# Two transformer layers with attention, squared-ReLU MLP and per-layer embedding gates

A Trainium2 kernel in Tile, and a series of changes to it. Each change is traced through the code, then its result is given.

`Program` holds the kernel as a list of steps. A chunk step brings a weight block into one of 4 `raw` slots on the sync queue, Scalar rounds it to an F32R `hi` tile (6 slots), Vector forms the remainder `lo` (5 slots), and TensorE multiplies both with activations kept as hi and lo halves. Follow-up work lives in generators that move one stage per chunk in `advance`, and further when a step waits in `until`; a stage after a `yield "tensor"` reached in a chunk's `advance` is issued by `finish_tensor`, normally behind that chunk's matmuls. PSUM is split into a ring `mm` of four banks and a ring `at` of two bank pairs, and `four_banks()` alternates quads between them. Tile gives each tile its slot at its first write and makes every reader wait for the writers traced before it.

## The inputs

The reference program's inputs, by name, type and shape:

~~~text
x: float32 [1, 256, 2048]
p: float32 [2, 1, 256, 256]
a_w_in: float32 [1, 2048, 9216]
a_w_out: float32 [1, 1024, 2048]
b_w_qg: float32 [1, 2048, 2096]
b_w_out: float32 [1, 2048, 2048]
kv_norm_g: float32 [2048]
w_kv_shared: float32 [2048, 3072]
cmp_pe_k: float32 [32, 128]
cmp_w1_k: float32 [4096, 256]
cmp_w2_k: float32 [256, 128]
cmp_pe_v: float32 [32, 128]
cmp_w1_v: float32 [4096, 256]
cmp_w2_v: float32 [256, 128]
attn_norm_g: float32 [2, 2048]
mlp_norm_g: float32 [2, 2048]
mlp_w1: float32 [2, 2048, 8192]
mlp_w2: float32 [2, 8192, 2048]
ple_norm_g: float32 [2, 2048]
ple_w_gate: float32 [2, 2048, 2048]
ple_w_proj: float32 [2, 256, 2048]
final_norm_g: float32 [2048]
~~~

## The kernel

This version passes the check below. Parts that the changes do not touch are left out, as marked.

~~~python
import math
from contextlib import ExitStack
import numpy as np
import concourse.bass as bass
import concourse.tile as tile
from concourse import mybir
from concourse._compat import with_exitstack
F32 = mybir.dt.float32
F32R = mybir.dt.float32r
AF = mybir.ActivationFunctionType
ALU = mybir.AluOpType
P = 128
D = 2048
T = 256
KT = D // P
DH = 128
EPS = 1e-6
SCALE = DH ** -0.5
NEG = -1e30
TINY = 1e-20
HA = 8
NGA = 3
HB = 16
GB = 4
NFB = 4
CH = 1024
ROPE_SWAP = [(j + 16) % 32 for j in range(32)]
DMA_AHEAD = 7
SPLIT_AHEAD = 3
RAW_BUFS, HI_BUFS, LO_BUFS = 4, 6, 5
G_ATTN, G_MLP, G_PLE, G_KV, G_FIN = 0, 2, 4, 6, 7
def f32(ap):
    return ap.bitcast(F32)
class Program:
    def __init__(self):
        self.steps, self.active, self.waiting, self.after = [], [], [], []
    def op(self, fn):
        self.steps.append((None, fn))
    def chunk(self, src, fn):
        self.steps.append((src, fn))
    def collect(self, fn):
        kept, self.steps = self.steps, []
        fn()
        got, self.steps = self.steps, kept
        return got
    def advance(self):
        started, self.waiting = self.waiting, []
        going = []
        for g in self.active + started:
            try:
                (self.after if next(g) == "tensor" else going).append(g)
            except StopIteration:
                pass
        self.active = going
    def finish_tensor(self):
        after, self.after = self.after, []
        for g in after:
            self.begin(g)
    def until(self, cond):
        for _ in range(100):
            if cond():
                return
            self.advance()
            self.finish_tensor()
        raise RuntimeError("a step waits for what no earlier step makes")
    def begin(self, g):
        try:
            next(g)
            self.active.append(g)
        except StopIteration:
            pass
    def run(self, load, copy, sub):
        srcs = [s for s, _ in self.steps if s is not None]
        raw, hi, lo = {}, {}, {}
        loaded = at = copied = subbed = 0
        for src, fn in self.steps:
            if src is None:
                g = fn()
                if g is not None:
                    self.begin(g)
                continue
            starting = at < KT // 2
            if starting:
                self.advance()
            ahead = max(0, min(SPLIT_AHEAD, at - KT // 2 + 2))
            while loaded < len(srcs) and loaded <= at + DMA_AHEAD:
                if loaded >= RAW_BUFS and loaded - RAW_BUFS >= subbed:
                    break
                raw[loaded] = load(loaded, srcs[loaded])
                loaded += 1
            while copied < loaded and copied <= at + ahead + (ahead > 0):
                hi[copied] = copy(copied, raw[copied])
                copied += 1
            while subbed < copied and subbed <= at + ahead:
                lo[subbed] = sub(subbed, raw.pop(subbed), hi[subbed])
                subbed += 1
            if not starting:
                self.advance()
            self.waiting += fn(hi.pop(at), lo.pop(at)) or []
            self.finish_tensor()
            at += 1
        self.until(lambda: not self.active and not self.waiting)
@with_exitstack
def kernel_body(ctx: ExitStack, tc: tile.TileContext, a: dict, out: bass.AP):
# ... lines 105 to 107 left out
    const = ctx.enter_context(tc.tile_pool(name="const", bufs=1))
    xpool = ctx.enter_context(tc.tile_pool(name="x", bufs=1))
    stat = ctx.enter_context(tc.tile_pool(name="stat", bufs=2))
    tmp = ctx.enter_context(tc.tile_pool(name="tmp", bufs=2))
    xap = ctx.enter_context(tc.tile_pool(name="xa", bufs=KT))
    wpool = ctx.enter_context(tc.tile_pool(name="w", bufs=4))
    pspool = ctx.enter_context(tc.tile_pool(name="ps", bufs=1, space=bass.MemoryType.PSUM))
    cur = {}
    def open_pool(key):
        es = ExitStack()
        cur[key] = es.enter_context(tc.tile_pool(name=key, reuse_waits="tile", bufs=1))
        cur[key + "/es"] = es
    def close_pool(key):
        cur.pop(key)
        cur.pop(key + "/es").close()
    def bank():
        return pspool.tile([P, 512], F32, tag="mm", name="mm", bufs=4)
    def banks2():
        return pspool.tile([P, 2, 512], F32, tag="at", name="at", bufs=2)
    gains = const.tile([P, 8, KT], F32, name="gains")
    nc.scalar.dma_start(gains, a["gains"])
    xp = [xpool.tile([P, 2 * T], F32, name=f"x{j}") for j in range(KT // 2)]
    x = [xp[k // 2][:, k % 2 * T:(k % 2 + 1) * T] for k in range(KT)]
    ones = const.tile([P, P], F32, name="ones")
    nc.vector.memset(ones, 1.0)
    ident = const.tile([P, P], F32, name="ident")
    ropeC = const.tile([32, T], F32, name="ropeC")
    ropeS = const.tile([32, T], F32, name="ropeS")
    pair = const.tile([P, 64], F32, name="pair")
    warm = const.tile([P, 1], F32, name="warm")
    nc.scalar.copy(warm, ones[:, :1])
    def load_x(j, half=None):
        c = slice(0, 2 * T) if half is None else slice(half * T, (half + 1) * T)
        nc.sync.dma_start(xp[j][:, c], a["xT"][:, j * 2 * T:(j + 1) * 2 * T][:, c])
    def load(n, src):
        t = wpool.tile([P, CH], F32, tag="raw", name="raw", bufs=RAW_BUFS)
        for c in pieces(n):
            nc.sync.dma_start(t[:, c], src[:, c])
        if n < KT // 2 - 1:
            load_x(n + 1)
        return t
    def pieces(n):
        return [slice(0, CH // 2), slice(CH // 2, CH)] if n == 0 else [slice(0, CH)]
    def copy(n, t):
        hi = wpool.tile([P, CH], F32R, tag="hi", name="whi", bufs=HI_BUFS)
        for c in pieces(n):
            nc.scalar.copy(hi[:, c], t[:, c])
        return hi
    def sub(n, t, hi):
        lo = wpool.tile([P, CH], F32R, tag="lo", name="wlo", bufs=LO_BUFS)
        for c in pieces(n):
            nc.vector.tensor_sub(lo[:, c], t[:, c], f32(hi)[:, c])
        return lo
    class Norm:
        def __init__(self):
            self.acc, self.n, self.done, self.r = None, 0, 0, None
        def square(self, k, eng=None):
            s = stat.tile([P, T], F32, tag="acc", name="acc") if self.n == 0 else \
                tmp.tile([P, T], F32, tag="sq", name="sq", bufs=3)
            if self.n == 0:
                self.acc = s
            if eng is None:
                nc.scalar.activation(s, x[k], AF.Square)
            else:
                eng.tensor_mul(s, x[k], x[k])
            self.n += 1
            return s
        def add(self, s, eng=None):
            if s is not self.acc:
                (eng or nc.vector).tensor_add(self.acc, self.acc, s)
            self.done += 1
        def column(self, parts):
            ps = banks2()[:, 0, :] if parity[0] else bank()
            for j in range(2):
                for i, p in enumerate(parts):
                    nc.tensor.matmul(ps[:, j:j + 1], p[:, j * P:(j + 1) * P], ones[:, :1],
                                     start=i == 0, stop=i == len(parts) - 1)
            return ps
        def root(self, ps):
            self.v, self.z = (stat.tile([P, 2], F32, tag=n, name=n) for n in ("sv", "sz"))
            nc.vector.tensor_scalar(self.v, ps[:, :2], 1.0 / D, EPS, op0=ALU.mult, op1=ALU.add)
            nc.scalar.activation(self.z, self.v, AF.Sqrt)
        def invert(self):
            v, z = self.v, self.z
            y, r = (stat.tile([P, 2], F32, tag=n, name=n) for n in ("sy", "col"))
            nc.vector.reciprocal(y, z)
            nc.vector.tensor_mul(z, y, y)
            nc.vector.scalar_tensor_tensor(z, z, -0.5, v, op0=ALU.mult, op1=ALU.mult)
            nc.vector.scalar_tensor_tensor(r, z, 1.5, y, op0=ALU.add, op1=ALU.mult)
            self.diag = stat.tile([P, T], F32, tag="diag", name="diag", bufs=1)
            for j in range(2):
                nc.vector.tensor_scalar_mul(self.diag[:, j * P:(j + 1) * P], ident, r[:, j:j + 1])
            self.col = r
        def spread(self, ps):
            nc.tensor.matmul(ps[:, 128:128 + T], ones, self.diag, start=True, stop=True)
            return ps[:, 128:128 + T]
        def factor(self, roped=False):
            while self.done < KT:
                yield
            yield "tensor"
            ps = self.column([self.acc])
            yield
            self.root(ps)
            yield
            self.invert()
            yield "tensor"
            rp = self.spread(ps)
            yield
            r = stat.tile([P, T], F32, tag="sr", name="sr", bufs=1)
            nc.scalar.copy(r, rp)
            if roped:
                yield
                self.rc = stat.tile([P, T], F32, tag="rc", name="rc", bufs=1)
                self.rs = stat.tile([32, T], F32, tag="rs", name="rs", bufs=1)
                nc.vector.tensor_mul(self.rs, r[:32, :], ropeS)
                nc.vector.tensor_copy(self.rc, r)
                nc.vector.tensor_mul(self.rc[:32, :], r[:32, :], ropeC)
            self.r = r
        @property
        def rb(self):
            return self.r
    def split_hi(k, gi):
        t = xap.tile([P, 2 * T], F32R, tag="xa", name="xa")
        nc.scalar.activation(t[:, :T], x[k], AF.Identity, scale=gains[:, gi, k:k + 1])
        return t
    def split_lo(t, k, gi):
        nc.vector.scalar_tensor_tensor(t[:, T:], x[k], gains[:, gi, k:k + 1], f32(t[:, :T]),
                                       op0=ALU.mult, op1=ALU.subtract)
    def split_x(k, gi, to):
        t = split_hi(k, gi)
        yield
        split_lo(t, k, gi)
        to[k] = t
    def renorm(k, gi, to, norm):
        t = split_hi(k, gi)
        s = norm.square(k)
        yield
        split_lo(t, k, gi)
        to[k] = t
        norm.add(s)
    def have(acts, k):
        prog.until(lambda: acts[k] is not None)
        return acts[k]
    def mm_tile(ps, hi, lo, col, rhs, first, last):
        nc.tensor.matmul(ps, hi[:, col:col + P], rhs, start=first, stop=False)
        nc.tensor.matmul(ps[:, :T], lo[:, col:col + P], rhs[:, :T], start=False, stop=last)
    def sum_halves(ps):
        s = tmp.tile([P, T], F32, tag="es", name="es", bufs=4)
        nc.scalar.copy(s, ps[:, :T])
        t = tmp.tile([P, T], F32, tag="et", name="et", bufs=7)
        nc.vector.tensor_add(t, ps[:, T:], s)
        return t
    parity = [0]
    def four_banks():
        parity[0] ^= 1
        if parity[0]:
            return [bank() for _ in range(4)]
        return [p[:, i, :] for p in (banks2(), banks2()) for i in range(2)]
    def delayed(g, n):
        for _ in range(n):
            yield
        yield from g
    def quad(src, nk, acts, done, hooks=None, single_ring=False, late=False):
        st = []
        for c in range(nk // 2):
            def step(hi, lo, c=c):
                if c == 0:
                    st.extend([bank() for _ in range(4)] if single_ring else four_banks())
# ... lines 276 to 285 left out
            for fn in (hooks or {}).get(c, ()):
                prog.op(fn)
    def single(src, acts, done, mid=(), ring=bank, one_half=False):
        st = []
        for c in range(2):
            def step(hi, lo, c=c):
                if c == 0:
                    st.append(ring())
                for i in range(8):
                    k = 8 * c + i
                    if one_half:
                        xg, ps = have(acts, k), st[0][:, :T]
                        wh, wl = hi[:, i * P:(i + 1) * P], lo[:, i * P:(i + 1) * P]
                        nc.tensor.matmul(ps, wh, xg[:, :T], start=k == 0, stop=False)
                        nc.tensor.matmul(ps, wh, xg[:, T:], start=False, stop=False)
                        nc.tensor.matmul(ps, wl, xg[:, :T], start=False, stop=k == KT - 1)
                        continue
                    mm_tile(st[0], hi, lo, i * P, have(acts, k), k == 0, k == KT - 1)
                return [done(st[0])] if c else []
            prog.chunk(src(c), step)
            if c == 0:
                for fn in mid:
                    prog.op(fn)
    def token_major(src, acts, done, hooks=None, ring=bank):
        st = []
        for c in range(KT // 2):
            def step(hi, lo, c=c):
                if c == 0:
                    if ring is bank:
                        st.extend([bank(), bank()])
                    else:
                        b = banks2()
                        st.extend([b[:, 0, :], b[:, 1, :]])
                for i in range(2):
                    k = 2 * c + i
                    xg = have(acts, k)
                    wh, wl = hi[:, i * 512:(i + 1) * 512], lo[:, i * 512:(i + 1) * 512]
                    for j in range(2):
                        xh, xl = xg[:, j * P:(j + 1) * P], xg[:, T + j * P:T + (j + 1) * P]
                        nc.tensor.matmul(st[j], xh, wh, start=k == 0, stop=False)
                        nc.tensor.matmul(st[j], xl, wh, start=False, stop=False)
                        nc.tensor.matmul(st[j], xh, wl, start=False, stop=k == KT - 1)
                return [done(j, st[j]) for j in range(2)] if c == KT // 2 - 1 else []
            prog.chunk(src(c), step)
            for fn in (hooks or {}).get(c, ()):
                prog.op(fn)
    def to_head(ps, norm, dst, roped, mark, late=0):
        t = sum_halves(ps)
        for _ in range(1 + late):
            yield
        while norm.r is None:
            yield
        if callable(dst):
            dst = dst()
        if not roped:
            nc.vector.tensor_mul(dst, t, norm.rb)
        else:
            sh = tmp.tile([32, T], F32, tag="rsh", name="rsh", bufs=2)
            nc.vector.stream_shuffle(sh, t[:32, :], ROPE_SWAP)
            nc.vector.tensor_mul(dst, t, norm.rc)
            nc.vector.tensor_mul(sh, sh, norm.rs)
            nc.vector.tensor_add(dst[:32, :], dst[:32, :], sh)
        mark()
    def split_to(dst, src):
        nc.scalar.copy(dst[:, :T], src)
        yield
        nc.vector.tensor_sub(dst[:, T:], src, f32(dst[:, :T]))
    def add_to_x(k, ps):
        nc.vector.tensor_add(x[k], ps[:, :T], x[k])
        nc.vector.tensor_add(x[k], ps[:, T:], x[k])
    def new_x():
        return [None] * KT
    def out_proj(src, nk, oT, gi, to, norm, hooks, single_ring):
        for q in range(4):
            def done(f, ps, q=q):
                add_to_x(4 * q + f, ps)
                yield
                yield from renorm(4 * q + f, gi, to, norm)
            quad(lambda c, q=q: src[q * (nk // 2) + c], nk, oT, done, hooks if q == 0 else None,
                 single_ring and q == 0, True)
            if q == 0 and single_ring:
                prog.op(lambda: parity.__setitem__(0, 1))
    def mlp(layer, xg, norm, to, norm2):
        for b in range(NFB):
            h = [None] * 16
            for q in range(4):
                def done(f, ps, q=q, h=h):
                    t = sum_halves(ps)
                    yield
                    while norm.r is None:
                        yield
                    nc.vector.scalar_tensor_tensor(t, t, 0.0, norm.rb, op0=ALU.max, op1=ALU.mult)
                    yield
                    nc.scalar.activation(t, t, AF.Square)
                    ht = cur["h"].tile([P, 2 * T], F32R, tag="h", name="h", bufs=20)
                    yield from split_to(ht, t)
                    h[4 * q + f] = ht
# ... lines 383 to 386 left out
                def done(f, ps, q=q, b=b):
                    k = 4 * q + f
                    add_to_x(k, ps)
                    if b == NFB - 1:
                        yield
                        yield from renorm(k, G_PLE + layer, to, norm2)
                base = layer * 128 + (b * 4 + q) * 8
                quad(lambda c, base=base: a["w2"][base + c], 16, h, done, late=True)
    def load_p(layer, to):
        for k in range(2):
            s = cur["h"].tile([P, T], F32, tag="ps", name="ps", bufs=2)
            nc.gpsimd.dma_start(s, a["pT"][layer][:, k * T:(k + 1) * T])
            t = cur["h"].tile([P, 2 * T], F32R, tag="pg", name="pg", bufs=2)
            yield
            yield from split_to(t, s)
            to[k] = t
    def ple(layer, pg, xg, norm, nxt, norm2, last):
        pj = [None] * KT
        def last_gate(ps):
            k = KT - 1
            prog.until(lambda: norm2.done == k)
            t = tmp.tile([P, T], F32, tag="et", name="et", bufs=7)
            nc.vector.tensor_mul(t, ps[:, :T], norm.rb)
# ... lines 410 to 413 left out
            s = norm2.square(k, nc.vector)
            col = norm2.column([norm2.acc, s])
            norm2.root(col)
            nc.scalar.activation(x[k], x[k], AF.Identity, scale=gains[:, G_FIN, k:k + 1])
            norm2.invert()
            r = norm2.spread(col)
            for i, (k0, n) in enumerate([(0, 1), (1, 1)] + [(2 * j, 2) for j in range(1, KT // 2)]):
                y = xp[k0 // 2][:, k0 % 2 * T:(k0 % 2 + n) * T]
                y3 = y.rearrange("p (n t) -> p n t", t=T)
                nc.vector.tensor_mul(y3, y3, r[:, None, :].to_broadcast([P, n, T]))
                (nc.sync, nc.scalar)[i % 2].dma_start(out[:, k0 * T:(k0 + n) * T], y)
            return
            yield
        def gate_done(k, ps):
            t = sum_halves(ps)
            for _ in range(k % 4 // 2):
                yield
            while norm.r is None:
                yield
            nc.vector.tensor_mul(t, t, norm.rb)
            yield
            nc.scalar.activation(t, t, AF.Sigmoid)
            yield
            nc.vector.tensor_mul(t, t, pj[k])
            nc.vector.tensor_add(x[k], x[k], t)
            yield
            if last or k < 12:
                s = norm2.square(k)
                if last:
                    nc.scalar.activation(x[k], x[k], AF.Identity, scale=gains[:, G_FIN, k:k + 1])
                yield
                norm2.add(s)
            else:
                yield from renorm(k, G_KV, nxt, norm2)
        for q in range(4):
            def proj_done(f, ps, q=q):
                s = tmp.tile([P, T], F32, tag="es", name="es", bufs=4)
                nc.scalar.copy(s, ps[:, :T])
                t = cur["h"].tile([P, T], F32, tag="pj", name="pj", bufs=8)
                nc.vector.tensor_add(t, ps[:, T:], s)
                pj[4 * q + f] = t
                return
                yield
            quad(lambda c, q=q: a["w_proj"][layer * 4 + q], 2, pg, proj_done)
            hooks = {4: [norm.factor]} if q == 0 else {}
            if q == 3 and not last:
                for c in range(6):
                    hooks[c] = [lambda k=k: split_x(k, G_KV, nxt) for k in (2 * c, 2 * c + 1)]
            if q == 3 and last:
                for f in range(4):
                    single(lambda c, f=f: a["w_gl"][2 * f + c], xg,
                           (lambda ps, k=12 + f: gate_done(k, ps)) if f < 3 else last_gate,
                           ring=lambda: banks2()[:, 0, :], one_half=f == 3)
            else:
                quad(lambda c, q=q: a["w_gate"][layer * 32 + q * 8 + c], KT, xg,
                     lambda f, ps, q=q: gate_done(4 * q + f, ps), hooks)
    n_a0, n_m0, n_p0, n_b1, n_m1, n_p1, n_fin = (Norm() for _ in range(7))
    x_a0, x_m0, x_p0, x_kv, x_a1, x_m1, x_p1 = (new_x() for _ in range(7))
    def start0():
        load_x(0, 0)
        load_x(0, 1)
        open_pool("A")
        pa = cur["A"]
        cur["mA0"] = pa.tile([P, NGA * P], F32, name="mA0")
        cur["mA1"] = pa.tile([P, NGA * T], F32, name="mA1")
    def tables():
        nc.sync.dma_start(ident, a["ident"])
        nc.sync.dma_start(ropeC, a["ropeC"])
        nc.sync.dma_start(ropeS, a["ropeS"])
        nc.sync.dma_start(cur["mA0"], a["mA0"])
        nc.sync.dma_start(cur["mA1"], a["mA1"])
    prog.op(start0)
    def start_x(k):
        yield from split_x(k, G_ATTN, x_a0)
        s = n_a0.square(k, nc.gpsimd)
        n_a0.add(s, nc.gpsimd)
    prog.op(lambda: start_x(0))
    prog.op(lambda: start_x(1))
    qk, va, ready = {}, {}, {}
    oT = [None] * HA
    def qk_done(h, i, ps):
        if i == 0:
            qk[h] = cur["A"].tile([P, 6 * T], F32, tag="qk", name="qk", bufs=2)
            ready[h] = 0
        def mark():
            ready[h] += 1
        yield from to_head(ps, n_a0, qk[h][:, i * T:(i + 1) * T], True, mark)
    def v_done(u, j, ps):
        while n_a0.r is None:
            yield
        v = cur["A"].tile([P, 512], F32, tag="v1", name="v1", bufs=3) if j else \
            cur["A"].tile([P, 2, 512], F32R, tag="v0", name="v0", bufs=3)
        col = n_a0.col[:, j:j + 1]
        nc.scalar.activation(v if j else v[:, 0], ps, AF.Identity, scale=col)
        if not j:
            yield
            nc.vector.scalar_tensor_tensor(v[:, 1], ps, col, f32(v[:, 0]), op0=ALU.mult, op1=ALU.subtract)
        va[u, j] = v
    sm = {}
    def a_scores(h):
        prog.until(lambda: ready.get(h) == 6)
        sb = banks2()
        flat, s0 = sb.rearrange("p a b -> p (a b)"), bank()
        for g in range(NGA):
            q, k = qk[h][:, g * T:(g + 1) * T], qk[h][:, (3 + g) * T:(4 + g) * T]
            nc.tensor.matmul(s0[:, g * P:(g + 1) * P], q[:, :P], k[:, :P], start=True, stop=True)
            nc.tensor.matmul(flat[:, g * T:(g + 1) * T], q[:, P:], k, start=True, stop=True)
        yield
        pa = cur["A"]
        p = pa.tile([P, NGA * (P + T)], F32, tag="p", name="p")
        s4 = pa.tile([P, 4], F32, tag="s4", name="s4", bufs=2)
        lo, parts = 0, []
        for j, (src, mask) in enumerate(((s0, cur["mA0"]), (flat, cur["mA1"]))):
            w = mask.shape[1]
            parts.append(p[:, lo:lo + w])
            nc.vector.tensor_tensor_reduce(out=parts[j], in0=src[:, :w], in1=mask, scale=-SCALE, scalar=3e38,
                                           op0=ALU.add, op1=ALU.min, accum_out=s4[:, j:j + 1])
            lo += w
        yield
        for j, d in enumerate(parts):
            nc.scalar.activation(d, d, AF.Exp, bias=s4[:, j:j + 1], scale=-1.0, accum_out=s4[:, 2 + j:3 + j])
        yield
        nc.vector.reciprocal(s4[:, 2:4], s4[:, 2:4])
        for j, d in enumerate(parts):
            nc.vector.tensor_scalar_mul(d, d, s4[:, 2 + j:3 + j])
        sm[h] = p
    def a_transpose(h):
        prog.until(lambda: h in sm)
        p = sm.pop(h)
        sb = banks2()
        flat, t0 = sb.rearrange("p a b -> p (a b)"), bank()
        w = NGA * P
        for g in range(NGA):
            nc.tensor.transpose(flat[:, g * T:g * T + P], p[:, g * P:(g + 1) * P], ident)
            nc.tensor.transpose(flat[:, g * T + P:(g + 1) * T], p[:, w + g * T:w + g * T + P], ident)
        for g in range(NGA):
            nc.tensor.transpose(t0[:, g * P:(g + 1) * P], p[:, w + g * T + P:w + (g + 1) * T], ident)
        yield
        pt = cur["A"].tile([P, NGA, 2, T], F32R, tag="pt", name="pt", bufs=2)
        pl = cur["A"].tile([P, w], F32, tag="pl", name="pl", bufs=2)
        early = flat[:, :NGA * T].rearrange("p (g t) -> p g t", g=NGA)
        nc.scalar.copy(pt[:, :, 0, :], early)
        nc.scalar.copy(pl, t0[:, :w])
        yield
        nc.vector.tensor_sub(pt[:, :, 1, :], early, f32(pt[:, :, 0, :]))
        sm[h, "T"] = pt, pl
    def a_pv(h, wide=False):
        units = {divmod(3 * h + g, 4)[0] for g in range(NGA)}
        prog.until(lambda: (h, "T") in sm and all((u, j) in va for u in units for j in range(2)))
        pt, pl = sm.pop((h, "T"))
        pv = (banks2()[:, 0, :] if wide else bank())[:, :T]
        for g in range(NGA):
            u, c = divmod(3 * h + g, 4)
            c = slice(c * P, (c + 1) * P)
            if g:
                nc.tensor.matmul(pv[:, P:], va[u, 1][:, c], pl[:, g * P:(g + 1) * P], start=False, stop=False)
            for vp, pp in ((0, 0), (0, 1), (1, 0)):
                nc.tensor.matmul(pv, va[u, 0][:, vp, c], pt[:, g, pp, :], start=g == vp == pp == 0,
                                 stop=g == NGA - 1 and vp == 1)
            if g == 0:
                nc.tensor.matmul(pv[:, P:], va[u, 1][:, c], pl[:, :P], start=False, stop=False)
        yield
        o = cur["A"].tile([P, 2 * T], F32R, tag="oT", name="oT", bufs=HA)
        yield from split_to(o, pv)
        oT[h] = o
    def v_unit(u, hooks=None, ring=bank):
        token_major(lambda c: a["w_v"][u * 8 + c], x_a0, lambda j, ps: v_done(u, j, ps), hooks, ring)
    hooks = {c: [lambda k=k: start_x(k) for k in (2 * c + 2, 2 * c + 3)] for c in range(7)}
    hooks[4].append(tables)
    hooks[7] = [lambda: n_a0.factor(True)]
    v_unit(0, hooks, banks2)
    prog.op(lambda: nc.vector.tensor_add(pair, ident[:, :64], ident[:, 64:]) and None)
    for h in range(HA):
        for i in range(6):
            single(lambda c, h=h, i=i: a["w_qk"][(h * 6 + i) * 2 + c], x_a0,
                   lambda ps, h=h, i=i: qk_done(h, i, ps),
                   [lambda h=h: a_scores(h - 1)] if h and i == 1 else
                   [lambda h=h: a_transpose(h - 1)] if h and i == 3 else ())
            if 0 < h < HA - 1 and i == 4:
                prog.op(lambda h=h: a_pv(h - 1))
        u = (1, 2, None, 3, 4, None, None, 5)[h]
        if h == HA - 1:
            v_unit(5, {2: [lambda: a_scores(HA - 1)], 6: [lambda: a_transpose(HA - 1)],
                       7: []})
        elif u:
            v_unit(u)
    out_proj(a["w_oA"], HA, oT, G_MLP, x_m0, n_m0,
             {0: [lambda: a_pv(HA - 2, True)], 1: [lambda: a_pv(HA - 1, True)]}, True)
    prog.op(lambda: close_pool("A"))
    prog.op(lambda: open_pool("h"))
    p0, p1 = [None] * 2, [None] * 2
    prog.op(lambda: load_p(0, p0))
    mlp(0, x_m0, n_m0, x_p0, n_p0)
    ple(0, p0, x_p0, n_p0, x_kv, n_b1, False)
    kvt, zt = {}, {}
    def start1():
# ... lines 610 to 618 left out
        kvt["vc"] = pb.tile([P, 2, GB * DH], F32R, name="vc")
        nc.gpsimd.memset(f32(kvt["vc"]), 0.0)
        kvt["m0"] = pb.tile([P, P], F32, name="m0")
        kvt["m1"] = pb.tile([P, T], F32, name="m1")
        kvt["mc"] = pb.tile([P, 2, 2, 16], F32, name="mc")
# ... lines 624 to 626 left out
        kvt["gs"] = pb.tile([P, 2, 64], F32, name="gs")
        for j in range(2):
            kvt["pc", j] = pb.tile([P, 2, P], F32, name=f"pc{j}")
            nc.gpsimd.memset(kvt["pc", j], 0.0)
        for n in ("w2_k", "w2_v"):
            zt[n] = pb.tile([P, 2, DH], F32, name=n)
            nc.gpsimd.dma_start(zt[n], a[n])
        for n in ("rcC", "rcS"):
            zt[n] = pb.tile([64, 32], F32, name=n)
# ... lines 636 to 638 left out
        for n in ("rk", "rv"):
            zt[n] = pc.tile([P, GB * T], F32, name=n)
        for j in range(2):
            zt["z", j] = pc.tile([P, 8, 2, GB, 16], F32R, name=f"z{j}")
            nc.gpsimd.memset(f32(zt["z", j]), 0.0)
        for n in ("pe_k", "pe_v"):
            zt[n] = pc.tile([P, 32], F32, name=n)
            nc.gpsimd.dma_start(zt[n], a[n])
    KW = 16 + 2 * T
    def k_or_o():
        return cur["O"].tile([P, 2 * KW], F32R, tag="ko", name="ko", bufs=HB // 2)
    def kt(g, part):
        return kvt["k", g][:, part * KW:(part + 1) * KW]
    def kt_blocks(g, part, i):
        return kt(g, part)[:, 16:].rearrange("p (j n t) -> p j n t", j=2, n=2)[:, :, i, :]
    def raw_quad(n, i, hooks=None):
        def done(f, ps):
            def mark():
                ready[n] = ready.get(n, 0) + 1
            yield from to_head(ps, n_b1, lambda: zt[n][:, f * T:(f + 1) * T], False, mark, f)
        quad(lambda c: a["w_kv"][i * 8 + c], KT, x_kv, done, hooks)
    def key_quad(n, i, which, hooks=None):
        def done(f, ps):
            t = tmp.tile([P, T], F32, tag="et", name="et", bufs=7)
            yield from to_head(ps, n_b1, t, True, lambda: None, 2 * f)
            t2 = t.rearrange("p (j t) -> p j t", j=2)
            yield
            nc.scalar.copy(kt_blocks(f, 0, which), t2)
            yield
            nc.vector.tensor_sub(kt_blocks(f, 1, which), t2, f32(kt_blocks(f, 0, which)))
            ready[n] = ready.get(n, 0) + 1
        quad(lambda c: a["w_kv"][i * 8 + c], KT, x_kv, done, hooks)
    def value_unit(n, i, hooks=None):
        def done(j, ps):
            col = n_b1.col[:, j:j + 1]
            if (n, 0) not in kvt:
                value_tiles(n, cur["S"])
            if j:
                nc.scalar.activation(kvt[n, 1], ps, AF.Identity, scale=col)
            else:
                v = kvt[n, 0]
                nc.scalar.activation(v[:, 0], ps, AF.Identity, scale=col)
                yield
                nc.vector.scalar_tensor_tensor(v[:, 1], ps, col, f32(v[:, 0]), op0=ALU.mult, op1=ALU.subtract)
            ready[n, j] = True
        token_major(lambda c: a["w_kv"][i * 8 + c], x_kv, done, hooks, banks2)
    def z_group(n, b):
        prog.until(lambda: ready.get("r" + n) == GB)
        raw, pe, z = zt["r" + n], zt["pe_" + n], zt["z", b % 2]
        zf = cur["C"].tile([P, GB, 15, 8], F32, tag="zf", name="zf", bufs=2)
# ... lines 689 to 701 left out
    def compress(n, ring, then):
        st = []
        for c in range(8):
            def step(hi, lo, c=c):
                b = c // 2
                prog.until(lambda: ("z", n, b) in ready)
                z = zt["z", b % 2]
                if c == 0:
                    st.append(ring()[:, :256])
                for i in range(4):
                    zl = z[:, 4 * (c % 2) + i].rearrange("p a g n -> p (a g n)")
                    cols = slice(i * 256, (i + 1) * 256)
                    nc.tensor.matmul(st[0], zl, hi[:, cols], start=c == 0 and i == 0, stop=False)
                    nc.tensor.matmul(st[0], zl, lo[:, cols], start=False, stop=c == 7 and i == 3)
                return [gelu(n, st[0])] if c == 7 else []
            prog.chunk(a["w_c1"][(0 if n == "k" else 8) + c], step)
            if c % 2 == 1:
                m, b = (n, c // 2 + 2) if c < 5 else (then, c // 2 - 2)
                if m:
                    prog.op(lambda m=m, b=b: z_group(m, b))
    def gelu(n, ps):
        s = tmp.tile([P, T], F32, tag="et", name="et", bufs=7)
        nc.scalar.copy(s, ps)
        yield
        yield "tensor"
        y = bank()[:64, :256]
        nc.tensor.matmul(y, pair, s, start=True, stop=True)
        yield
        t = tmp.tile([64, T], F32, tag="et", name="et", bufs=7)
        u = tmp.tile([64, T], F32, tag="et", name="et", bufs=7)
        nc.scalar.activation(t, y, AF.Square)
        yield
        nc.vector.tensor_scalar(t, t, 0.044715, 1.0, op0=ALU.mult, op1=ALU.add)
        nc.vector.tensor_mul(t, y, t)
        yield
        nc.scalar.activation(t, t, AF.Tanh, scale=math.sqrt(2.0 / math.pi))
        yield
        nc.vector.scalar_tensor_tensor(u, t, 1.0, y, op0=ALU.add, op1=ALU.mult)
        yield
        yield "tensor"
        ps = bank()
        for k in range(2):
            nc.tensor.transpose(ps[:, k * 64:(k + 1) * 64], u[:, k * P:(k + 1) * P], ident[:64, :64])
        yield
        uT = cur["B"].tile([P, P], F32, name="uT", tag="uT", bufs=2)
        nc.scalar.copy(uT, ps[:, :P])
        yield
        yield "tensor"
        yield from (comp_k(uT) if n == "k" else comp_v(uT))
    def comp_k(uT):
        ps = bank()
        for k in range(2):
            nc.tensor.matmul(ps[:64, :DH], uT[:, k * 64:(k + 1) * 64], zt["w2_k"][:, k, :],
                             start=k == 0, stop=k == 1)
        yield
        kc = cur["B"].tile([64, DH], F32, name="kc")
        nc.scalar.mul(kc, ps[:64, :DH], 0.5)
        yield
        w = cur["B"].tile([64, 32], F32, name="kcr")
        nc.vector.tensor_mul(w[:, :16], kc[:, 16:32], zt["rcS"][:, :16])
        nc.vector.tensor_mul(w[:, 16:], kc[:, :16], zt["rcS"][:, 16:])
        nc.vector.tensor_mul(kc[:, :32], kc[:, :32], zt["rcC"])
        nc.vector.tensor_add(kc[:, :32], kc[:, :32], w)
        yield
        yield "tensor"
        ps = bank()
        nc.tensor.transpose(ps[:, :64], kc, ident[:64, :64])
        yield
        for g in range(GB):
            nc.scalar.copy(kt(g, 0)[:, :16], ps[:, 16 * g:16 * g + 16])
        yield
        for g in range(GB):
            nc.vector.tensor_sub(kt(g, 1)[:, :16], ps[:, 16 * g:16 * g + 16], f32(kt(g, 0)[:, :16]))
        ready["kc"] = True
    def comp_v(uT):
        ps = bank()
        for g in range(GB):
            for k in range(2):
                nc.tensor.matmul(ps[:16, g * DH:(g + 1) * DH], uT[:, k * 64 + 16 * g:k * 64 + 16 * g + 16],
                                 zt["w2_v"][:, k, :], start=k == 0, stop=k == 1)
        yield
        v = kvt["vc"]
        nc.scalar.mul(v[:16, 0], ps[:16, :], 0.5)
        yield
        nc.vector.scalar_tensor_tensor(v[:16, 1], ps[:16, :], 0.5, f32(v[:16, 0]), op0=ALU.mult, op1=ALU.subtract)
        ready["vc"] = True
    def zipped(one, two):
        for i in range(max(len(one), len(two))):
            prog.steps += one[i] if i < len(one) else []
            prog.steps += two[i] if i < len(two) else []
    def by_chunk(steps):
        out = []
        for s in steps:
            if s[0] is not None:
                out.append([])
            out[-1].append(s)
        return out
    def both(f, g):
        zipped(by_chunk(prog.collect(f)), by_chunk(prog.collect(g)))
# ... lines 801 to 808 left out
    def value_tiles(n, pool):
        kvt[n, 0] = pool.tile([P, 2, GB * DH], F32R, name=n + "0")
        kvt[n, 1] = pool.tile([P, GB * DH], F32, name=n + "1")
    def start_heads():
        close_pool("C")
        open_pool("S")
    prog.op(start_heads)
    def pt_tile():
        return cur["S"].tile([P, 6 * T], F32R, tag="pt", name="pt", bufs=1)
    def q_tile():
        return cur["S"].tile([P, 2 * T], F32R, tag="qT", name="qT", bufs=1)
    def gates(hi, lo):
        def go():
            hi3, lo3 = (f32(t).rearrange("p (k c) -> p k c", c=64) for t in (hi, lo))
            w = []
            for t in (pt_tile(), q_tile()):
                t4 = t.rearrange("p (k a c) -> p k a c", a=2, c=64)
                k0 = len(w)
                w += [t[:, k * P:(k + 1) * P] for k in range(t4.shape[1])]
                nc.scalar.copy(t4[:, :, 0, :], hi3[:, k0:len(w)])
                nc.vector.tensor_copy(t4[:, :, 1, :], lo3[:, k0:len(w)])
            yield
            yield "tensor"
            ps = bank()
            for k in range(KT):
                nc.tensor.matmul(ps, w[k], have(x_a1, k),
                                 start=k == 0, stop=k == KT - 1)
            yield
            t = sum_halves(ps)
            yield
            yield "tensor"
            ps = bank()
            for j in range(2):
                nc.tensor.matmul(ps[:, j * 64:(j + 1) * 64], t[:, j * P:(j + 1) * P], pair, start=True, stop=True)
            yield
            for j in range(2):
                nc.scalar.activation(kvt["gs"][:, j], ps[:, j * 64:(j + 1) * 64], AF.Sigmoid,
                                     scale=n_b1.col[:, j:j + 1])
            ready["gs"] = True
        return [go()]
    prog.chunk(a["w_g"], gates)
    qT = {}
    def q_done(h, ps):
        t = tmp.tile([P, T], F32, tag="et", name="et", bufs=7)
        sh = tmp.tile([32, T], F32, tag="rsh", name="rsh", bufs=2)
        nc.vector.tensor_mul(t, ps[:, :T], n_b1.rc)
        nc.vector.stream_shuffle(sh, ps[:32, :T], ROPE_SWAP)
        nc.vector.tensor_mul(sh, sh, n_b1.rs)
        nc.vector.tensor_add(t[:32, :], t[:32, :], sh)
        yield
        d = q_tile()
        nc.scalar.copy(d[:, :T], t)
        nc.vector.tensor_sub(d[:, T:], t, f32(d[:, :T]))
        qT[h] = d
    def b_scores(h, ring=bank):
# ... lines 864 to 879 left out
        p = ps.tile([P, 3 * T], F32, tag="p", name="p", bufs=2)
        nm = ps.tile([P, 6], F32, tag="nm", name="nm", bufs=3)
        sums = ps.tile([P, 3, 2], F32, tag="sums", name="sums", bufs=3)
        ce = ps.tile([P, 32], F32, tag="ce", name="ce", bufs=3)
# ... lines 884 to 915 left out
    def b_transpose(h):
# ... lines 917 to 925 left out
        pl = cur["S"].tile([P, T], F32, tag="pl", name="pl", bufs=1)
# ... lines 927 to 933 left out
    pairs = {}
    def b_pv(h, wide=False):
        prog.until(lambda: ("bT", h) in sm and "vc" in ready)
        g = h // 4
# ... lines 938 to 974 left out
def _quads(w):
    k, n = w.shape
    return w.reshape(k // 256, 2, P, n // 512, 512).transpose(3, 0, 2, 1, 4).reshape(-1, P, CH)
def _singles(w):
    n = w.shape[1] // P
    return w.reshape(2, 8, P, n, P).transpose(3, 0, 2, 1, 4).reshape(-1, P, CH)
def _feature_major(v):
    k = v.shape[1]
    return v.T.reshape(k // P, P, -1).transpose(1, 0, 2).reshape(P, -1)
def _tables():
# ... lines 985 to 987 left out
    def cs(pos):
        ang = pos.astype(f)[:, None] * inv[None, :]
        c, s = np.cos(ang).astype(f), np.sin(ang).astype(f)
        return np.concatenate([c, c], 1), np.concatenate([-s, s], 1)
# ... lines 992 to 994 left out
    c, s = cs(np.tile(cmp_pos, GB))
# ... lines 996 to 1036 left out
def kernel(**inputs):
# ... lines 1038 to 1044 left out
    args = {n: nc.dram_tensor(f"in_{n}", v.shape, _mybir.dt.from_np(v.dtype), kind="ExternalInput").ap()
            for n, v in laid.items()}
    out = nc.dram_tensor("out_0", (P, KT * T), F32, kind="ExternalOutput").ap()
# ... lines 1048 to 1053 left out
~~~

## The check

Each version is built for the chip and then run in the instruction-level simulator with its race detector on. The run must end, and the outputs must be finite and agree with the reference within bounds. A version can fail by a data race (a PSUM bank conflict among them), a semaphore race, a deadlock, NaN or inf, wrong values, a read of memory that it has not written, or a refusal by the build. The simulator fills memory that was never written with NaN and refuses most reads of bytes that still belong to an earlier tile. Tile gives a tile its slot at its first write; tiles of one tag take their slots in the order in which the code first writes them, while other ready work may be reordered; a deadlock over slots is found when the kernel is built.

## Change 1, to the kernel above

~~~diff
--- before.py
+++ after.py
@@ -210,6 +210,7 @@
             self.root(ps)
             yield
             self.invert()
+            yield
             yield "tensor"
             rp = self.spread(ps)
             yield
@@ -417,11 +418,10 @@
             nc.scalar.activation(x[k], x[k], AF.Identity, scale=gains[:, G_FIN, k:k + 1])
             norm2.invert()
             r = norm2.spread(col)
-            for i, (k0, n) in enumerate([(0, 1), (1, 1)] + [(2 * j, 2) for j in range(1, KT // 2)]):
-                y = xp[k0 // 2][:, k0 % 2 * T:(k0 % 2 + n) * T]
-                y3 = y.rearrange("p (n t) -> p n t", t=T)
-                nc.vector.tensor_mul(y3, y3, r[:, None, :].to_broadcast([P, n, T]))
-                (nc.sync, nc.scalar)[i % 2].dma_start(out[:, k0 * T:(k0 + n) * T], y)
+            for j in range(KT // 2):
+                x2 = xp[j].rearrange("p (n t) -> p n t", t=T)
+                nc.vector.tensor_mul(x2, x2, r[:, None, :].to_broadcast([P, 2, T]))
+                (nc.sync, nc.scalar)[j % 2].dma_start(out[:, 2 * j * T:(2 * j + 2) * T], xp[j])
             return
             yield
         def gate_done(k, ps):
@@ -499,16 +499,12 @@
             ready[h] += 1
         yield from to_head(ps, n_a0, qk[h][:, i * T:(i + 1) * T], True, mark)
     def v_done(u, j, ps):
+        if j == 0:
+            va[u] = cur["A"].tile([P, 2, 512], F32, tag="va", name="va", bufs=3)
         while n_a0.r is None:
             yield
-        v = cur["A"].tile([P, 512], F32, tag="v1", name="v1", bufs=3) if j else \
-            cur["A"].tile([P, 2, 512], F32R, tag="v0", name="v0", bufs=3)
-        col = n_a0.col[:, j:j + 1]
-        nc.scalar.activation(v if j else v[:, 0], ps, AF.Identity, scale=col)
-        if not j:
-            yield
-            nc.vector.scalar_tensor_tensor(v[:, 1], ps, col, f32(v[:, 0]), op0=ALU.mult, op1=ALU.subtract)
-        va[u, j] = v
+        nc.scalar.activation(va[u][:, j, :], ps, AF.Identity, scale=n_a0.col[:, j:j + 1])
+        ready["v", u, j] = True
     sm = {}
     def a_scores(h):
         prog.until(lambda: ready.get(h) == 6)
@@ -549,32 +545,27 @@
         for g in range(NGA):
             nc.tensor.transpose(t0[:, g * P:(g + 1) * P], p[:, w + g * T + P:w + (g + 1) * T], ident)
         yield
-        pt = cur["A"].tile([P, NGA, 2, T], F32R, tag="pt", name="pt", bufs=2)
-        pl = cur["A"].tile([P, w], F32, tag="pl", name="pl", bufs=2)
-        early = flat[:, :NGA * T].rearrange("p (g t) -> p g t", g=NGA)
-        nc.scalar.copy(pt[:, :, 0, :], early)
-        nc.scalar.copy(pl, t0[:, :w])
-        yield
-        nc.vector.tensor_sub(pt[:, :, 1, :], early, f32(pt[:, :, 0, :]))
-        sm[h, "T"] = pt, pl
+        pt = cur["A"].tile([P, NGA * (P + T)], F32, tag="pt", name="pt", bufs=2)
+        nc.scalar.copy(pt[:, :NGA * T], flat[:, :NGA * T])
+        nc.vector.tensor_copy(pt[:, NGA * T:], t0[:, :w])
+        sm[h, "T"] = pt
     def a_pv(h, wide=False):
         units = {divmod(3 * h + g, 4)[0] for g in range(NGA)}
-        prog.until(lambda: (h, "T") in sm and all((u, j) in va for u in units for j in range(2)))
-        pt, pl = sm.pop((h, "T"))
-        pv = (banks2()[:, 0, :] if wide else bank())[:, :T]
-        for g in range(NGA):
-            u, c = divmod(3 * h + g, 4)
-            c = slice(c * P, (c + 1) * P)
-            if g:
-                nc.tensor.matmul(pv[:, P:], va[u, 1][:, c], pl[:, g * P:(g + 1) * P], start=False, stop=False)
-            for vp, pp in ((0, 0), (0, 1), (1, 0)):
-                nc.tensor.matmul(pv, va[u, 0][:, vp, c], pt[:, g, pp, :], start=g == vp == pp == 0,
-                                 stop=g == NGA - 1 and vp == 1)
-            if g == 0:
-                nc.tensor.matmul(pv[:, P:], va[u, 1][:, c], pl[:, :P], start=False, stop=False)
+        prog.until(lambda: (h, "T") in sm and all(("v", u, 1) in ready for u in units))
+        pt = sm.pop((h, "T"))
+        pv = banks2()[:, 0, :] if wide else bank()
+        for j in range(2):
+            for g in range(NGA):
+                u, c = divmod(3 * h + g, 4)
+                v = va[u][:, j, c * P:(c + 1) * P]
+                if j == 0:
+                    nc.tensor.matmul(pv[:, :T], v, pt[:, g * T:(g + 1) * T], start=g == 0, stop=False)
+                else:
+                    nc.tensor.matmul(pv[:, P:T], v, pt[:, NGA * T + g * P:NGA * T + (g + 1) * P], start=False,
+                                     stop=g == NGA - 1)
         yield
         o = cur["A"].tile([P, 2 * T], F32R, tag="oT", name="oT", bufs=HA)
-        yield from split_to(o, pv)
+        yield from split_to(o, pv[:, :T])
         oT[h] = o
     def v_unit(u, hooks=None, ring=bank):
         token_major(lambda c: a["w_v"][u * 8 + c], x_a0, lambda j, ps: v_done(u, j, ps), hooks, ring)
~~~

The change adds a `yield` between `invert` and `spread` in `factor`, writes the output in whole `xp[j]` tiles, and keeps V and the transposed probabilities in layer-0 attention as single F32 tiles. Two things are to be checked: whether the bank `ps` stays owned by `factor` until `spread` has written it and `r` is copied out, and whether `a_pv` reads only halves of `va[u]` already written.

`column` takes `banks2()[:, 0, :] if parity[0] else bank()`, the ring the running quad leaves free, and the next `four_banks()` takes that ring whole. In layer 0 `out_proj` ends with `parity[0]` at 0, so the next quad runs at 1 on `mm`; a factor in it takes one of two `at` slots, and the following quad needs both.

Begun after chunk 4 of eight, as `hooks = {4: [norm.factor]}` does in `ple` (the line that begins it for `mlp` is left out), factor issues `column` in chunk 5, `root` in 6, `invert` in 7. The new `yield` moves `spread` behind the matmuls of the next quad's chunk 0. There the first pair takes the other `at` slot and the second pair's matmul in `mm_tile` waits for `ps`. `ps` is freed by `nc.scalar.copy(r, rp)`, which needs `spread`, which stands behind that matmul. Five `lo` slots and four `raw` slots then fill.

In `v_done`, `j == 0` is traced before `j == 1`, so `a_pv` reads written halves. The circle over `at` stays closed.

Verdict: it deadlocks.

Result: the version deadlocked.

~~~text
DeadlockException: Deadlock detected!
Tile at_4801 (needed by I-4810, InstMatmult from kernel.py::253) is waiting for a slot of tag 'at' (without tag= or offset=, a tile's tag is its name) of pool 'ps' (bufs=2); all of that tag's slots are held by at_4710, at_4800.
Tile wlo_4855 (needed by I-4856, InstTensorTensor from kernel.py::159) is waiting for a slot of tag 'lo' of pool 'w' (bufs=5); all of that tag's slots are held by wlo_4708, wlo_4733, wlo_4759, wlo_4790, wlo_4823.
Tile raw_4877 (needed by I-4878, InstDMACopy from kernel.py::145) is waiting for a slot of tag 'raw' (without tag= or offset=, a tile's tag is its name) of pool 'w' (bufs=4); all of that tag's slots are held by raw_4755, raw_4786, raw_4819, raw_4851.
If the tiles on a line above must be live at the same time, raise bufs= for their tag or give some of them another tag.
[cut]
~~~

## Change 2, to the kernel above

~~~diff
--- before.py
+++ after.py
@@ -417,11 +417,10 @@
             nc.scalar.activation(x[k], x[k], AF.Identity, scale=gains[:, G_FIN, k:k + 1])
             norm2.invert()
             r = norm2.spread(col)
-            for i, (k0, n) in enumerate([(0, 1), (1, 1)] + [(2 * j, 2) for j in range(1, KT // 2)]):
-                y = xp[k0 // 2][:, k0 % 2 * T:(k0 % 2 + n) * T]
-                y3 = y.rearrange("p (n t) -> p n t", t=T)
-                nc.vector.tensor_mul(y3, y3, r[:, None, :].to_broadcast([P, n, T]))
-                (nc.sync, nc.scalar)[i % 2].dma_start(out[:, k0 * T:(k0 + n) * T], y)
+            for j in range(KT // 2):
+                x2 = xp[j].rearrange("p (n t) -> p n t", t=T)
+                nc.vector.tensor_mul(x2, x2, r[:, None, :].to_broadcast([P, 2, T]))
+                (nc.sync, nc.scalar)[j % 2].dma_start(out[:, 2 * j * T:(2 * j + 2) * T], xp[j])
             return
             yield
         def gate_done(k, ps):
@@ -499,16 +498,12 @@
             ready[h] += 1
         yield from to_head(ps, n_a0, qk[h][:, i * T:(i + 1) * T], True, mark)
     def v_done(u, j, ps):
+        if j == 0:
+            va[u] = cur["A"].tile([P, 2, 512], F32, tag="va", name="va", bufs=3)
         while n_a0.r is None:
             yield
-        v = cur["A"].tile([P, 512], F32, tag="v1", name="v1", bufs=3) if j else \
-            cur["A"].tile([P, 2, 512], F32R, tag="v0", name="v0", bufs=3)
-        col = n_a0.col[:, j:j + 1]
-        nc.scalar.activation(v if j else v[:, 0], ps, AF.Identity, scale=col)
-        if not j:
-            yield
-            nc.vector.scalar_tensor_tensor(v[:, 1], ps, col, f32(v[:, 0]), op0=ALU.mult, op1=ALU.subtract)
-        va[u, j] = v
+        nc.scalar.activation(va[u][:, j, :], ps, AF.Identity, scale=n_a0.col[:, j:j + 1])
+        ready["v", u, j] = True
     sm = {}
     def a_scores(h):
         prog.until(lambda: ready.get(h) == 6)
@@ -549,32 +544,27 @@
         for g in range(NGA):
             nc.tensor.transpose(t0[:, g * P:(g + 1) * P], p[:, w + g * T + P:w + (g + 1) * T], ident)
         yield
-        pt = cur["A"].tile([P, NGA, 2, T], F32R, tag="pt", name="pt", bufs=2)
-        pl = cur["A"].tile([P, w], F32, tag="pl", name="pl", bufs=2)
-        early = flat[:, :NGA * T].rearrange("p (g t) -> p g t", g=NGA)
-        nc.scalar.copy(pt[:, :, 0, :], early)
-        nc.scalar.copy(pl, t0[:, :w])
-        yield
-        nc.vector.tensor_sub(pt[:, :, 1, :], early, f32(pt[:, :, 0, :]))
-        sm[h, "T"] = pt, pl
+        pt = cur["A"].tile([P, NGA * (P + T)], F32, tag="pt", name="pt", bufs=2)
+        nc.scalar.copy(pt[:, :NGA * T], flat[:, :NGA * T])
+        nc.vector.tensor_copy(pt[:, NGA * T:], t0[:, :w])
+        sm[h, "T"] = pt
     def a_pv(h, wide=False):
         units = {divmod(3 * h + g, 4)[0] for g in range(NGA)}
-        prog.until(lambda: (h, "T") in sm and all((u, j) in va for u in units for j in range(2)))
-        pt, pl = sm.pop((h, "T"))
-        pv = (banks2()[:, 0, :] if wide else bank())[:, :T]
-        for g in range(NGA):
-            u, c = divmod(3 * h + g, 4)
-            c = slice(c * P, (c + 1) * P)
-            if g:
-                nc.tensor.matmul(pv[:, P:], va[u, 1][:, c], pl[:, g * P:(g + 1) * P], start=False, stop=False)
-            for vp, pp in ((0, 0), (0, 1), (1, 0)):
-                nc.tensor.matmul(pv, va[u, 0][:, vp, c], pt[:, g, pp, :], start=g == vp == pp == 0,
-                                 stop=g == NGA - 1 and vp == 1)
-            if g == 0:
-                nc.tensor.matmul(pv[:, P:], va[u, 1][:, c], pl[:, :P], start=False, stop=False)
+        prog.until(lambda: (h, "T") in sm and all(("v", u, 1) in ready for u in units))
+        pt = sm.pop((h, "T"))
+        pv = banks2()[:, 0, :] if wide else bank()
+        for j in range(2):
+            for g in range(NGA):
+                u, c = divmod(3 * h + g, 4)
+                v = va[u][:, j, c * P:(c + 1) * P]
+                if j == 0:
+                    nc.tensor.matmul(pv[:, :T], v, pt[:, g * T:(g + 1) * T], start=g == 0, stop=False)
+                else:
+                    nc.tensor.matmul(pv[:, P:T], v, pt[:, NGA * T + g * P:NGA * T + (g + 1) * P], start=False,
+                                     stop=g == NGA - 1)
         yield
         o = cur["A"].tile([P, 2 * T], F32R, tag="oT", name="oT", bufs=HA)
-        yield from split_to(o, pv)
+        yield from split_to(o, pv[:, :T])
         oT[h] = o
     def v_unit(u, hooks=None, ring=bank):
         token_major(lambda c: a["w_v"][u * 8 + c], x_a0, lambda j, ps: v_done(u, j, ps), hooks, ring)
~~~

The change writes the output in whole `xp[j]` tiles and replaces the split V and probability tiles of layer-0 attention with single F32 tiles `va` and `pt`. Two things are to be checked: whether the start flags in `a_pv` make each column of `pv` sum exactly its own products, and whether `ready["v", u, 1]` implies that both halves of `va[u]` are written and still hold their slot.

`pv` is one bank that serves this group alone. The matmul with `j == 0`, `g == 0` carries `start` and writes columns 0 to 255; by the Trainium skill's "PSUM — Partial Sum Buffer" it clears the bank's written bits, overwrites, and sets the bits of those columns. The next two add to all 256. The three `j == 1` matmuls write `pv[:, P:T]` with `start=False`, onto set bits, so they add. Columns 0 to 127 hold three products and columns 128 to 255 hold six, which matches `pt`: its part from `t0` carries only the second query block.

The two `v_done` generators of a unit enter `waiting` side by side and `advance` keeps their order, so the `j == 0` activation is traced before the `j == 1` activation that precedes `ready["v", u, 1]`. Tag `va` has three slots for six units. Units 3, 4 and 5 follow units 0, 1 and 2, whose last readers are `a_pv(1)`, `a_pv(2)` and `a_pv(3)`, traced in heads 2, 3 and 4. The new units are traced after heads 3, 4 and 7, so every release they need lies earlier.

Verdict: it passes the check.

Result: the version passed the check.

## Change 3, on top of change 2

This one passes the check and is taken as given; later changes start from it.

~~~diff
--- before.py
+++ after.py
@@ -476,11 +476,12 @@
         cur["mA0"] = pa.tile([P, NGA * P], F32, name="mA0")
         cur["mA1"] = pa.tile([P, NGA * T], F32, name="mA1")
     def tables():
-        nc.sync.dma_start(ident, a["ident"])
-        nc.sync.dma_start(ropeC, a["ropeC"])
-        nc.sync.dma_start(ropeS, a["ropeS"])
-        nc.sync.dma_start(cur["mA0"], a["mA0"])
-        nc.sync.dma_start(cur["mA1"], a["mA1"])
+        nc.gpsimd.dma_start(ident, a["ident"])
+        nc.vector.tensor_add(pair, ident[:, :64], ident[:, 64:])
+        nc.gpsimd.dma_start(ropeC, a["ropeC"])
+        nc.gpsimd.dma_start(ropeS, a["ropeS"])
+        nc.gpsimd.dma_start(cur["mA0"], a["mA0"])
+        nc.gpsimd.dma_start(cur["mA1"], a["mA1"])
     prog.op(start0)
     def start_x(k):
         yield from split_x(k, G_ATTN, x_a0)
@@ -568,11 +569,8 @@
         oT[h] = o
     def v_unit(u, hooks=None, ring=bank):
         token_major(lambda c: a["w_v"][u * 8 + c], x_a0, lambda j, ps: v_done(u, j, ps), hooks, ring)
-    hooks = {c: [lambda k=k: start_x(k) for k in (2 * c + 2, 2 * c + 3)] for c in range(7)}
-    hooks[4].append(tables)
-    hooks[7] = [lambda: n_a0.factor(True)]
-    v_unit(0, hooks, banks2)
-    prog.op(lambda: nc.vector.tensor_add(pair, ident[:, :64], ident[:, 64:]) and None)
+    v_unit(0, {**{c: [lambda k=k: start_x(k) for k in (2 * c + 2, 2 * c + 3)] for c in range(7)},
+               7: [tables, lambda: n_a0.factor(True)]}, banks2)
     for h in range(HA):
         for i in range(6):
             single(lambda c, h=h, i=i: a["w_qk"][(h * 6 + i) * 2 + c], x_a0,
@@ -712,7 +710,6 @@
     def gelu(n, ps):
         s = tmp.tile([P, T], F32, tag="et", name="et", bufs=7)
         nc.scalar.copy(s, ps)
-        yield
         yield "tensor"
         y = bank()[:64, :256]
         nc.tensor.matmul(y, pair, s, start=True, stop=True)
@@ -727,7 +724,6 @@
         nc.scalar.activation(t, t, AF.Tanh, scale=math.sqrt(2.0 / math.pi))
         yield
         nc.vector.scalar_tensor_tensor(u, t, 1.0, y, op0=ALU.add, op1=ALU.mult)
-        yield
         yield "tensor"
         ps = bank()
         for k in range(2):
@@ -735,7 +731,6 @@
         yield
         uT = cur["B"].tile([P, P], F32, name="uT", tag="uT", bufs=2)
         nc.scalar.copy(uT, ps[:, :P])
-        yield
         yield "tensor"
         yield from (comp_k(uT) if n == "k" else comp_v(uT))
     def comp_k(uT):
@@ -752,7 +747,6 @@
         nc.vector.tensor_mul(w[:, 16:], kc[:, :16], zt["rcS"][:, 16:])
         nc.vector.tensor_mul(kc[:, :32], kc[:, :32], zt["rcC"])
         nc.vector.tensor_add(kc[:, :32], kc[:, :32], w)
-        yield
         yield "tensor"
         ps = bank()
         nc.tensor.transpose(ps[:, :64], kc, ident[:64, :64])
@@ -817,7 +811,6 @@
                 w += [t[:, k * P:(k + 1) * P] for k in range(t4.shape[1])]
                 nc.scalar.copy(t4[:, :, 0, :], hi3[:, k0:len(w)])
                 nc.vector.tensor_copy(t4[:, :, 1, :], lo3[:, k0:len(w)])
-            yield
             yield "tensor"
             ps = bank()
             for k in range(KT):
@@ -825,7 +818,6 @@
                                  start=k == 0, stop=k == KT - 1)
             yield
             t = sum_halves(ps)
-            yield
             yield "tensor"
             ps = bank()
             for j in range(2):
~~~

## Change 4, on top of change 3

~~~diff
--- before.py
+++ after.py
@@ -569,8 +569,11 @@
         oT[h] = o
     def v_unit(u, hooks=None, ring=bank):
         token_major(lambda c: a["w_v"][u * 8 + c], x_a0, lambda j, ps: v_done(u, j, ps), hooks, ring)
-    v_unit(0, {**{c: [lambda k=k: start_x(k) for k in (2 * c + 2, 2 * c + 3)] for c in range(7)},
-               7: [tables, lambda: n_a0.factor(True)]}, banks2)
+    hooks = {c: [lambda k=k: start_x(k) for k in (2 * c + 2, 2 * c + 3)] for c in range(7)}
+    hooks[4].append(tables)
+    hooks[7] = [lambda: n_a0.factor(True)]
+    v_unit(0, hooks, banks2)
+    prog.op(lambda: nc.vector.tensor_add(pair, ident[:, :64], ident[:, 64:]) and None)
     for h in range(HA):
         for i in range(6):
             single(lambda c, h=h, i=i: a["w_qk"][(h * 6 + i) * 2 + c], x_a0,
~~~

The change moves `tables` from chunk 7 of `v_unit(0)` to chunk 4 and adds a second computation of `pair` after that unit. Two things are to be checked: whether the GpSimd queue reaches the load of `ident` without needing Vector work queued behind the `tensor_add` in `tables`, and whether both writes of `pair` read a filled `ident` and precede the matmuls that use `pair`.

`hooks[4]` holds `start_x(10)`, `start_x(11)` and then `tables`. When `tables` is traced, the `start_x` generators for `k` 0 to 9 have issued their GpSimd squares and sums, and those for 10 and 11 have issued only `split_hi` on Scalar. The squares read `xp[0]` to `xp[4]`, filled by the two halves in `start0` and by `load_x` in the first four `load` calls, which take four free `raw` slots. The `sq` ring of three is freed by GpSimd's own sums. The `ident` load behind them thus asks for no Vector instruction; the later `tensor_sub` and `split_lo` work behind the `tensor_add` waits for `ident`, and nothing in `ident`'s path waits for that work.

Both `tensor_add` instructions on `pair` are traced after the load of `ident`, so each waits for its completion. They run on Vector, read the same two column ranges and write the same 64 columns, so the second leaves the same values. The matmuls with `pair` stand in `gelu` and `gates`, both layer-1 steps traced after `v_unit(0)` and the second write. `n_a0.factor(True)`, begun after chunk 7, reads `ident` after its load as well.

Verdict: it passes the check.

Result: the version passed the check.
